# A change to a kernel

A Trainium2 kernel in raw Bass. Each change is traced through the code before it is run; then its result is given, and at the end why.

## The inputs

From the reference program:

~~~python
D_MODEL = 1024
BATCH = 1
SEQ = 512
DEPTH = 1
CHUNK = 64
Q_BLOCK = 128
CONV_DIM = D_MODEL // 2
CONV_WIDTH = 3
N_HEADS = 8
NOPE_DIM = 64
ROPE_DIM = 32
V_DIM = 64
Q_LORA = 384
KV_LORA = 256
ROPE_THETA = 10000.0
D_FF = 2816
PLE_DIM = 256
EPS = 1e-6
QK_DIM = NOPE_DIM + ROPE_DIM
SPLIT_SIZES = (CONV_DIM, CONV_DIM, CONV_DIM, Q_LORA, KV_LORA, ROPE_DIM, D_MODEL, D_MODEL)
N_IN = CONV_DIM * 3 + Q_LORA + KV_LORA + ROPE_DIM + 2 * D_MODEL
DEPTH_2 = 2
N_MIXERS = 3
EXPAND = 2
D_INNER = EXPAND * D_MODEL
GLA_HEADS = 4
GLA_DK = D_MODEL // GLA_HEADS
GLA_DV = D_INNER // GLA_HEADS
GLA_RANK = 16
GLA_GATE_NORM = 16.0
GLA_CHUNK = 64
DSA_HEADS = 16
DSA_HEAD_DIM = D_INNER // DSA_HEADS
IDX_HEADS = 8
IDX_DIM = 64
TOPK_MAX = 256
ATTN_SCALE = DSA_HEAD_DIM ** -0.5
INDEX_SCALE = (IDX_HEADS ** -0.5) * (IDX_DIM ** -0.5)
CONV_WIDTH_2 = 31
ROPE_THETA_2 = 500000.0
DSA_ROT_DIM = DSA_HEAD_DIM // 4
IDX_ROT_DIM = IDX_DIM // 4
ALPHA = (2 * DEPTH_2) ** 0.25
NORM_EPS = 1e-5
def setup_inputs(seed=0):
    out = dict(first_inputs(seed))
    for name, value in second_inputs(seed + 1).items():
        if name != "x":
            out[name + "_2"] = value
    return out
def setup_inputs(seed=0):
    import zlib
    import numpy as np
    out = dict(_drawn_inputs(seed))
    spreads = {}
    factors = {'g_q_lat': 8.0,
     'g_kv_lat': 7.359,
     'b_ffn_conv': 7.149,
     'gla_b_a_2': 7.194,
     'gla_gn_g_2': 8.0}
    for name, (base, spread) in spreads.items():
        noise = np.random.default_rng([zlib.crc32(name.encode()), seed]).standard_normal(out[name].shape)
        drawn = base * np.exp(spread * noise) if base else spread * noise
        out[name] = __import__('jax').numpy.asarray(drawn.astype(out[name].dtype))
    for name, factor in factors.items():
        out[name] = (out[name] * factor).astype(out[name].dtype)
    return out
~~~

## The kernel

This version passes the check below. Parts that the changes do not touch are left out, as marked.

~~~python
import numpy as np
from contextlib import ExitStack
import concourse.bass as bass
from concourse import mybir
F32 = mybir.dt.float32
F32R = mybir.dt.float32r
I32 = mybir.dt.int32
U32 = mybir.dt.uint32
ACT = mybir.ActivationFunctionType
ALU = mybir.AluOpType
P = 128
T = 512
QT = T // P
D = 1024
KD = D // P
# ... lines 16 to 27 left out
GH, GDK, GDV, GRANK = 4, 256, 512, 16
# ... lines 29 to 73 left out
def gla_set(kind, p):
    if kind == "g":
        return [f"g{b}_{p}" for b in GLA_BLOCKS]
    return [f"{x}_{p}" for x in {"v": ("v0", "v1", "v2", "v3"), "k": ("q0", "k0", "q1", "k1"), "y": ("y0", "y1", "y2", "y3")}[kind]]
# ... lines 78 to 84 left out
def index_groups():
    parts = ((0, 3), (3, 6), (6, KD))
    pairs = [(q, x) for q in range(1, QT) for x in range(IH)]
    return [(n // 3, *parts[n % 3], pairs[2 * n:2 * n + 2]) for n in range(len(pairs) // 2)]
# ... lines 89 to 114 left out
CONST_COLS = [("ident", P), ("ones", T), ("mla_bias", T), ("causal", T), ("tri", P), ("reset", T),
# ... lines 116 to 124 left out
class Steps:
    def __init__(self, sem, names, n=1):
        self.sem, self.names, self.n = sem, names, n
        self.per = len(names)
        self.credit = max(self.per, 1)
        self.total = self.credit + n * self.per
        self.next = 0
    def at(self, name, i=0):
        return i * self.per + (self.credit + self.names.index(name) + 1)
    def done(self, ins, name):
        assert self.names[self.next] == name, (self.names[self.next], name)
        self.next = (self.next + 1) % self.per
        ins.then_inc(self.sem, 1)
def q_span(j):
    start = sum(T - (P * m + CHUNK) for m in range(j))
    return start, T - (P * j + CHUNK)
GLA_BANK = [(5, 0), (6, 0), (6, q_span(1)[1]), (5, q_span(0)[1])]
GLA_PACK = [sum(T - P * m for m in range(j)) for j in range(QT)]
GLA_AT = sum(T - P * m for m in range(QT))
def build(nc, ins, out):
    ctx = ExitStack()
    with ctx:
# ... lines 147 to 159 left out
        fbuf = eb[:, 8:16, :]
        r2 = sb("r2", [P, 32 * T], F32R)
        fx = sb("fx", [P, 12, T], F32)
# ... lines 163 to 167 left out
        ps = [ctx.enter_context(nc.psum_tensor(f"bank{b}", [P, T], F32)) for b in range(8)]
# ... lines 169 to 173 left out
        ident, ones = const("ident"), const("ones")[:, 0:P]
        rs, acc, sq = fx[:, 0, :], fx[:, 1, :], fx[:, 2, :]
        def pair(at, n, x=r2):
# ... lines 177 to 189 left out
        p_hi, p_lo = pair(24, 2)
        p_early_hi, p_early_lo = pair(0, 2)
# ... lines 192 to 210 left out
        INDEX_BANKS = (0, 1, 3, 4, 5, 6)
# ... lines 212 to 248 left out
        S = {}
# ... lines 250 to 253 left out
        stage("start", 1,
              [f"{a}{m}" for m in M8 for a in ("hi", "sq")] + ["sqrt", "sin", "abs"],
              [f"{a}{m}" for m in M8 for a in ("lo", "acc") if (a, m) != ("acc", 0)]
              + ["rs", "pos", "ang0", "turn", "whole", "red1", "red2", "red3", "clip"],
              ["sum"])
        LB = range(5)
        stage("lat", 1,
              [f"sq{b}" for b in LB[:4]] + ["sqrt_q", "sq4", "hi0", "hi1", "hi2", "sqrt_kv", "hi3", "hi4", "cos"],
# ... lines 262 to 265 left out
        stage("attn", 1,
              ["qf_0", "k0h", "k1h", "kh_0", "qh_0"] + [f"vh{t}" for t in V4] + sum([attn_period(ATTN_ACT, p) for p in range(NH // 2)], []),
              ["k0l", "k1l", "sw_0", "ss_0", "qc_0", "qa_0", "kl_0", "ct_0", "ql_0"] + [f"vl{t}" for t in V4]
              + sum([attn_period(ATTN_DVE, p) for p in range(NH // 2)], []),
              ["q_0"] + sum([attn_period(ATTN_PE, p) for p in range(NH // 2)], []))
        stage("mix", KD // 2,
# ... lines 272 to 278 stand in the diff
              ["rs"] + [x for m in range(0, KD, 2) for x in [f"{a}{m + n}" for n in range(2) for a in ("sc", "h")] + [f"lo{m}", f"lo{m + 1}"]] + ["rs2"],
              ["e0", "sum", "e1", "root", "e2"] + [f"r{m}" for m in M8] + ["row2"])
        for half in (0, 1):
            stage(f"up{half}", HJ, ["g0", "ge", "v0", "hi"],
                  ["g", "g1", "g2", "v", "v1", "v2", "pr", "lo"], [])
            if half == 0:
                stage("rope", 1, ["sin", "abs", "cos", "ph0", "ph1"],
                      ["pos", "ang0", "ang1", "turn", "whole", "red1", "red2", "red3", "clip", "quarter", "sin0", "sin1", "pl0", "pl1"], [])
# ... lines 287 to 293 stand in the diff
              ["rs"] + res_pairs(["sc", "h"], "lo"), ["e4", "sum", "e5", "root", "e6"])
        stage("ple1", 1, ["g0", "g1", "sq0", "g2", "sq1", "g3", "sq2", "sq3"] + [f"{a}{m}" for m in range(4, KD) for a in ("g", "sq")],
              ["e0", "e1", "e2", "v1", "e3", "v2", "v3"] + [f"{a}{m}" for m in range(4, KD - 1) for a in "ev"] + [f"e{KD - 1}"], [])
        stage("res3", 1, ["sqrt"] + res_pairs(["hi"], "t"), ["rs"] + res_pairs(["sc", "h"], "lo"), ["sum", "root"])
        QK = ["q0", "q1", "k0", "k1"]
# ... lines 299 to 320 left out
        for p in range(GH):
            first, inner, last, n = p == 0, 0 < p < GH - 1, p == GH - 1, p + 1
# ... lines 323 to 325 left out
            gla_act += gla_names(p, *["z3", "z0"] * last, *[f"osq{b}" for b in GLA_BLOCKS])
# ... lines 327 to 335 left out
            if first:
                gla_dve += gla_names(n, *VL) + gla_scan_dve(1, n) + gla_names(n, "m1qt", "l1qt", "m1kt") + gla_names(p, "y0")
                gla_dve += gla_names(n, "l1kt", "m1ks") + gla_names(p, "y1") + gla_names(n, "l1ks") + gla_names(p, "y2") + gla_queries_dve(1, n)
                gla_dve += gla_names(p, "y3") + gla_names(n, "l1qj") + gla_names(p, "y4", "y5") + gla_scan_dve(0, n + 1) + gla_names(p, "y6", "y7")
            elif inner:
                gla_dve += gla_names(n, "l1qt", "m1kt", "l1kt", "m1ks", "l1ks") + gla_queries_dve(1, n) + gla_names(n, "vl0", "vl1", "vl2")
                gla_dve += gla_names(p, "y0") + gla_names(n, "l1qj") + gla_names(p, "y1") + gla_names(n, "vl3") + gla_names(p, "y2")
                gla_dve += gla_scan_dve(0, n + 1) + gla_names(p, "y3", *["y4", "y5", "y6", "y7"] * (n < GH - 1))
            else:
                gla_dve += gla_names(p - 1, "y4", "y5", "y6", "y7")
# ... lines 346 to 351 left out
            else:
                gla_pe += gla_names(p - 1, *Y[2:])
        stage("gla", 1, gla_act, gla_dve, gla_pe)
        def ln_stage(name):
# ... lines 356 to 362 stand in the diff
            first = ["g0", "g1", "hi0", "g2", "hi1", "t0", "g3", "hi2", "t1", "hi3", "t2", "t3"]
            late = [x for m in range(4, KD) for x in (f"g{m}", f"hi{m}", f"t{m}")]
            if t:
                stage(name, 1, first + late,
# ... lines 367 to 378 left out
        for g, (n, first, end, tiles) in enumerate(index_groups()):
# ... lines 380 to 393 left out
        stage("dsa", 1, dsa_act,
              sum([dsa_slot(DSA_DVE, n) + [f"ol_{x}" for x in dsa_late(n - DH + 3)] for n in range(-3, DH)], []),
              sum([dsa_slot(DSA_PE, n) for n in range(-2, DH)], []))
        ln_stage("ln2")
        ple_stage("ple3", False)
        ORDER = ["start", "lat", "attn", "mix", "wo", "res1", "up0", "rope", "down0", "up1", "down1", "res2",
                 "ple1", "res3", "gla_a", "gla", "ln1", "ple2", "idx", "dsa", "ln2", "ple3"]
        value_rows, weight_rows = fx[:, 2, :], fx[0:IH, 1, :]
        LN_BANKS = {"ln1": (4, 5, 6, 3), "ln2": (5, 6, 7, 2)}
        def ln_column(n):
            return st[:, 32 + 4 * n:36 + 4 * n]
        ln_half, ln_total, ln_squares = fx[:, 0, :], fx[:, 1, :], fx[:, 2, :]
# ... lines 406 to 410 left out
        def ln_square(m):
            return fx[:, 3 + m % 2, :]
# ... lines 413 to 416 left out
        def enter(eng, who, name, others=("act", "dve", "pe"), after=None, drained=True):
            k = ORDER.index(name)
            if k:
                before = S[after or ORDER[k - 1]][who]
                eng.wait_ge(before.sem, before.total)
# ... lines 422 to 433 left out
        def _(sp):
# ... lines 435 to 460 left out
            def load_index_keys(r):
                keys, weights = U0["idx"] + 2, U0["idx"] + 5
                blocks = raw[:, r, :].rearrange("p (k n) -> p k n", n=P)
                sp.dma_start(blocks[:, :, ID:ID + IH], ins["weights"][weights].rearrange("p (k n) -> p k n", n=P)[:, :, 0:IH]).then_inc(wi_in, 16)
                sp.wait_ge(wi_in, 16)
                sp.dma_start(blocks[:, :, 0:ID], ins["weights"][keys].rearrange("p (k n) -> p k n", n=P)[:, :, 0:ID]).then_inc(landed[r], 16)
# ... lines 467 to 477 left out
            for i, name in enumerate(("positions", "positions_2")):
# ... lines 479 to 505 left out
            def load_round(k):
                for u in range(k * RAW, (k + 1) * RAW):
                    sp.wait_ge(split_ready, u - RAW + 1)
                    load_from(U0["res1"] - 1 if u == U0["res2"] else u - 1 if U0["up0"] <= u < U0["res2"] else u - 2, u % RAW)
            load_rounds(first, U0["up0"] // RAW)
            load_round(U0["up0"] // RAW)
            load_rounds(U0["up0"] // RAW + 1, U0["res2"] // RAW, 1)
            load_round(U0["res2"] // RAW)
            load_rounds(U0["res2"] // RAW + 1, gla_first)
# ... lines 515 to 530 left out
            for who in ("act", "dve", "pe"):
                sp.wait_ge(end[who].sem, end[who].total)
            sp.wait_ge(out_sem, 16 * KD)
        @block.gpsimd
        def _(pool):
            values = [attn_unit("V0"), attn_unit("V1")]
            heads = [attn_unit(f"h{n}") for n in range(NH)]
            def missing(u):
                return sum(x % RAW == u % RAW and u > x for x in values)
            def split(u, r, free, w=8 * P):
# ... lines 541 to 546 left out
                pool.tensor_scalar(hi, raw[:, r, 0:w], 1.0, 0.0, ALU.mult, ALU.add).then_inc(hi_ready, 1)
# ... lines 548 to 566 left out
        def _(pe):
            def split_mm(o, ah, al, bh, bl, start, stop, skip=False):
                pe.matmul(o, ah, bh, start=start, stop=False, skip_group_check=skip)
                pe.matmul(o, ah, bl, start=False, stop=False, skip_group_check=skip)
                return pe.matmul(o, al, bh, start=False, stop=stop, skip_group_check=skip)
            def blocks(o, s, kbs, xh, xl, stop=True, start=True):
                for n, (kb, k) in enumerate(kbs):
                    mm = split_mm(o, w_hi[:, s, kb], w_lo[:, s, kb], xh[:, k], xl[:, k],
                                  start and n == 0, stop and n == len(kbs) - 1)
                return mm
            def unit(u, parity, bank, xh=op_hi, xl=op_lo):
                pe.wait_ge(split_ready, u + 1)
                blocks(ps[bank][:, :], parity, [(k, k) for k in range(8)], xh, xl).then_inc(unit_done, 1)
            def full_sum(bank, x=acc):
                return pe.matmul(ps[bank][:, :], ones, x, start=True, stop=True)
            def row_sum(bank, column, *tiles):
                for t in range(QT):
                    for n, x in enumerate(tiles):
# ... lines 585 to 590 stand in the diff
                return mm
            def blockwise(u0, before, units=range(4)):
                d = S[before]["dve"]
                for c in units:
                    pe.wait_ge(split_ready, u0 + c + 1)
# ... lines 596 to 606 left out
            z.done(full_sum(4), "sum")
# ... lines 608 to 611 left out
            blocks(ps[5][:, :], 0, [(k, k) for k in range(6)], op_hi, op_lo, stop=False)
            pe.wait_ge(d.sem, d.at("acc2"))
            z.done(row_sum(4, 0, acc), "sum_q")
            blocks(ps[5][:, :], 0, [(k, k) for k in range(6, KD)], op_hi, op_lo, start=False).then_inc(unit_done, 1)
# ... lines 616 to 618 left out
            blocks(ps[6][:, :], 1, [(k, k) for k in range(4)], op_hi, op_lo, stop=False)
            pe.wait_ge(d.sem, d.at("acc4"))
            z.done(row_sum(4, 0, fx[:, 9, :]), "sum_kv")
            blocks(ps[6][:, :], 1, [(k, k) for k in range(4, 6)], op_hi, op_lo, start=False, stop=False)
            pe.wait_ge(d.sem, d.at("rs_kv"))
            z.done(row(ps[4], ln_column(4)), "root_kv")
            blocks(ps[6][:, :], 1, [(k, k) for k in range(6, KD)], op_hi, op_lo, start=False).then_inc(unit_done, 1)
            lat_d = d
            a, d, z = enter(pe, "pe", "attn", ())
            def conv_unit(n, first, end):
# ... lines 629 to 637 left out
                mm = blocks(ps[1 + n % 2][:, :], u % 2, [(k, k) for k in range(first, end)], op_hi, op_lo, end == 8, first == 0)
                if end == 8:
                    mm.then_inc(unit_done, 1)
            def mix_gate(n, first, end):
# ... lines 642 to 648 left out
                mm = blocks(ps[n][:, :], u % 2, [(k, k) for k in range(first, end)], op_hi, op_lo, end == 8, first == 0)
                if end == 8:
                    mm.then_inc(unit_done, 1)
            def mla_query(n):
# ... lines 653 to 658 left out
                z.done(blocks(ps[0][:, :], u % 2, [(k, k) for k in range(3)], qn_hi, qn_lo), f"q_{n}")
            def mla_key(n):
# ... lines 661 to 663 left out
                blocks(ps[0][:, :], attn_unit(f"h{n}") % 2, [(3 + k, k) for k in range(2)], kvn_hi, kvn_lo).then_inc(unit_done, 1)
# ... lines 665 to 751 left out
            def mix_out(u, s, m):
                pe.wait_ge(split_ready, u + 1)
                blocks(ps[4 * m + 2][:, :], s, [(k, k) for k in range(4)], ya_hi, ya_lo)
                blocks(ps[4 * m + 3][:, :], s, [(4 + k, k) for k in range(4)], ob_hi, ob_lo).then_inc(unit_done, 1)
# ... lines 756 to 777 left out
            for m in range(KD):
                u = U0["wo"] + m
                pe.wait_ge(split_ready, u + 1)
                if m >= 2:
                    pe.wait_ge(a.sem, a.at(f"sq{m - 2}"))
                if m:
                    unit(u, u % 2, m % 2, mix_hi, mix_lo)
                else:
# ... lines 786 to 794 stand in the diff
                    mm.then_inc(unit_done, 1)
            wo_a, wo_d = a, d
            a, d, z = enter(pe, "pe", "res1", (), drained=False)
# ... lines 798 to 807 stand in the diff
                pe.wait_ge(a.sem, a.at(f"e{m - 2}"))
                ple_part("res1", m, m, p_early_hi, p_early_lo)
            def square_row(m):
                pe.wait_ge(a.sem, a.at(f"sq{m}"))
                x = fx[:, (2, 11)[m % 2], :]
                for t in range(QT):
                    mm = pe.matmul(ps[5][:, t:t + 1], x[:, t * P:(t + 1) * P], ones[:, 0:1], start=m == 0 and t == 0, stop=m == KD - 1,
                                   skip_group_check=True)
# ... lines 816 to 838 left out
            pe.wait_ge(a.sem, a.at(f"sq{KD - 2}"))
            blocks(ps[4][:, :], u % 2, [(k, k) for k in range(3)], op_hi, op_lo, stop=False)
            pe.wait_ge(d.sem, d.at("rs2"))
            z.done(row(ps[6], ln_column(3)), "row2")
            blocks(ps[4][:, :], u % 2, [(k, k) for k in range(3, KD)], op_hi, op_lo, start=False).then_inc(unit_done, 1)
            res1_a = a
            for half in (0, 1):
# ... lines 846 to 848 left out
                if half:
                    for n in range(2):
                        unit(u + n, (u + n) % 2, 4 + n)
                    with pe.Fori(0, (HJ - 1) // 2) as i:
                        for e in range(2):
                            blk = i * 2 + (1 + e)
                            for n, x in enumerate("gv"):
                                pe.wait_ge(d.sem, d.at("pr" if x == "g" else "lo", blk - 2))
                                unit(blk * 2 + (u + n), (u + n) % 2, (4 if e else 6) + n)
                else:
# ... lines 859 to 863 left out
                    for blk in range(4, HJ):
                        for n, x in enumerate("gv"):
# ... lines 866 to 910 left out
            def res_blockwise(u, a, d, embedded):
                for c in range(4):
                    s = (u + c) % 2
                    pe.wait_ge(split_ready, u + c + 1)
                    for kk in range(2):
# ... lines 916 to 919 left out
                                pe.wait_ge(a.sem, a.at(f"e{4 + m}"))
                            pe.matmul(ps[m][:, :], w_hi[:, s, 4 * kk + m], op_hi[:, k], start=k == 0, stop=False)
                            pe.matmul(ps[m][:, :], w_lo[:, s, 4 * kk + m], op_hi[:, k], start=False, stop=False)
                        pe.wait_ge(d.sem, d.at(f"lo{k}"))
                        for m in range(4):
                            mm = pe.matmul(ps[m][:, :], w_hi[:, s, 4 * kk + m], op_lo[:, k], start=False, stop=k == KD - 1)
                    mm.then_inc(unit_done, 1)
            down_a, down_d = a, d
            a, d, z = enter(pe, "pe", "res2", (), drained=False)
            pe.wait_ge(split_ready, U0["res2"] + 1)
            rope_d = S["rope"]["dve"]
# ... lines 931 to 940 stand in the diff
                pe.wait_ge(a.sem, a.at(f"e{m + 2}"))
                ple_part("res2", m + 4, m, p_hi, p_lo)
            enter(pe, "pe", "ple1", ())
            res_blockwise(U0["ple1"], a, d, True)
            for m in range(4, KD):
                if m in (4, 7):
                    pe.wait_ge(a.sem, a.at("k6" if m == 4 else "k7"))
                unit(U0["ple1"] + m, m % 2, m)
# ... lines 949 to 961 stand in the diff
            a, d, z = enter(pe, "pe", "gla_a", ())
            u = U0["gla_a"]
            res_blockwise(u, res3_a, res3_d, False)
            unit(u + 4, 0, 4)
            pe.wait_ge(d.sem, d.at("al"))
            pe.wait_ge(split_ready, u + 6)
            for m in range(KD):
                if m >= 4:
                    pe.wait_ge(d.sem, d.at(f"mn{m - 4}"))
                mm = blocks(ps[4 + (m + 1) % 4][:, :], 1, [(m, 0)], ga_hi, ga_lo)
# ... lines 972 to 981 left out
            def gla_gate(b, p):
                if p == 0:
                    pe.wait_ge(gla_d.sem, gla_d.at(f"mn{4 + (3, 0, 1, 2).index(b)}"))
                    bank = 4 + (b + 2) % 4
                else:
                    bank = b
# ... lines 988 to 994 left out
                unit(u, u % 2, bank)
# ... lines 996 to 1019 left out
            def gla_products(b, p):
# ... lines 1021 to 1026 left out
                for j in range(QT):
# ... lines 1028 to 1031 left out
                    bank, o = GLA_BANK[j]
                    mm = split_mm(ps[bank][:, o:o + n], ks_h[:, t], ks_l[:, t], qj_h[:, q0:q0 + n], qj_l[:, q0:q0 + n],
# ... lines 1034 to 1050 left out
            def gla_project(p, first=0, end=KD):
# ... lines 1052 to 1055 left out
                for m in range(first, end):
# ... lines 1057 to 1061 left out
                    bank = (7, 0, 1, 2)[m % 4]
# ... lines 1063 to 1066 left out
                    elif m < 4:
                        if p < GH - 1:
                            pe.wait_ge(d.sem, d.at(f"vl{bank}_{p + 1}"))
                        else:
                            pe.wait_ge(d.sem, d.at(f"y{m + 4}_{p - 1}"))
                    else:
                        pe.wait_ge(yd.sem, yd.at(f"y{m - 4}{name}"))
                        if p == GH - 2:
                            pe.wait_ge(a.sem, a.at(f"osqrt_{p + 1}" if bank == 7 else f"z{bank}_{p + 1}"))
                    for k in GLA_ORDER:
                        if m == 0:
                            pe.wait_ge(d.sem, d.at(f"ol{k}_{p}"))
                        mm = blocks(ps[bank][:, :], u % 2, [(4 * (m % 2) + k, k)], oh, ol, k == GLA_ORDER[-1], k == GLA_ORDER[0])
# ... lines 1080 to 1083 left out
            def first_mean(name):
                d, z = S[name]["dve"], S[name]["pe"]
                pe.wait_ge(d.sem, d.at("s1"))
                z.done(full_sum(LN_BANKS[name][2], ln_half), "row")
                z.done(row_sum(LN_BANKS[name][3], 0, ln_half), "part")
            def ln_rows(name):
                a, d, z = S[name]["act"], S[name]["dve"], S[name]["pe"]
                def project(m):
# ... lines 1092 to 1096 left out
                    elif m == 2:
                        pe.wait_ge(d.sem, d.at("y7"))
                        pe.wait_ge(a.sem, a.at("s2n"))
                    mm = blocks(ps[m % 3][:, :], (U0[name] + c) % 2, [(2 * (m % 4) + n, n) for n in range(2)], p_hi, p_lo)
                    if m % 4 < 3:
                        z.done(mm, f"e{m}")
                    else:
                        mm.then_inc(unit_done, 1)
# ... lines 1105 to 1118 stand in the diff
                z.done(row(ln_mean, ln_column(1)), "mean")
                pe.wait_ge(d.sem, d.at("rs"))
                z.done(row(ln_rs, ln_column(4)), "root")
                project(6)
                project(7)
# ... lines 1124 to 1217 left out
            blocks(ps[2][:, :], (u + 6) % 2, [(k, k) for k in range(KD)], x2_hi, x2_lo).then_inc(unit_done, 1)
            def index_gate(n, first, end):
# ... lines 1220 to 1222 left out
                mm = blocks(ps[7 if n % 2 else 2][:, :], dsa_unit(f"z{n}") % 2, [(k, k) for k in range(first, end)], x2_hi, x2_lo,
# ... lines 1224 to 1227 left out
            for g, (gate, first, end, tiles) in enumerate(index_groups()):
# ... lines 1229 to 1251 left out
            def dsa_projection(n, first, end):
# ... lines 1253 to 1256 left out
                mm = blocks(ps[n % 2][:, :], dsa_unit(f"p{n}") % 2, [(k, k) for k in range(first, end)], x2_hi, x2_lo, end == 8, first == 0)
# ... lines 1258 to 1296 left out
            def dsa_out(pair, c, first=0, end=8):
# ... lines 1298 to 1300 left out
                for b in range(first, end):
                    m, k = b // 4, 4 * c + b % 4
                    bank = (0, 3)[pair % 2] + m
# ... lines 1304 to 1314 left out
                    mm = split_mm(ps[bank][:, :], w_hi[:, u % 2, b], w_lo[:, u % 2, b], oz_hi(k), oz_lo(k), k == 0, k == DH - 1)
# ... lines 1316 to 1371 left out
        def _(act):
# ... lines 1373 to 1398 left out
            sqs = sweep((2, 11))
            for m in M8:
                act.wait_ge(x_in[m // 2] if m else x_first, 16)
                a.done(act.activation(op_hi[:, m], h[:, m], ACT.Copy, scale=gcol("g_mix_pre", m)), f"hi{m}")
                if m >= 3:
                    act.wait_ge(d.sem, d.at(f"acc{m - 2}"))
                a.done(act.activation(sqs(m) if m else ps[7][:, :], h[:, m], ACT.Square), f"sq{m}")
            act.wait_ge(cst_in, 16)
            act.wait_ge(z.sem, z.at("sum"))
# ... lines 1408 to 1564 left out
            act.wait_ge(z.sem, z.at("sum"))
# ... lines 1566 to 1582 left out
            for half in (0, 1):
# ... lines 1584 to 1610 left out
                if half == 0:
# ... lines 1612 to 1625 left out
                    act.wait_ge(ra.sem, ra.total)
# ... lines 1627 to 1633 left out
            def res_root(bank):
                act.wait_ge(z.sem, z.at("sum"))
# ... lines 1636 to 1720 left out
            def gla_gate(b, p):
# ... lines 1722 to 1726 left out
                bank = b if p else 4 + (b + 2) % 4
# ... lines 1728 to 1816 left out
            for p in range(GH):
                first, inner, last = p == 0, 0 < p < GH - 1, p == GH - 1
# ... lines 1819 to 1864 left out
            def layer_norm(name, k, n):
# ... lines 1866 to 1889 left out
                act.wait_ge(d.sem, d.at("var"))
# ... lines 1891 to 1932 left out
            for b in range(5):
# ... lines 1934 to 1937 left out
                bank = ps[INDEX_BANKS[b]]
# ... lines 1939 to 2035 left out
        def _(dve):
# ... lines 2037 to 2040 left out
            def add(steps, name, o, x, y):
                steps.done(dve.tensor_tensor(o, x, y, ALU.add), name)
# ... lines 2043 to 2046 left out
            def at(tile, i):
                return tile[:, bass.ds(i, 1), :].rearrange("p a t -> p (a t)")
# ... lines 2049 to 2095 left out
            sqs = sweep((2, 11))
            for m in M8:
                sync(a, f"hi{m}")
                stt(d, f"lo{m}", op_lo[:, m], h[:, m], gcol("g_mix_pre", m), op_hi[:, m].bitcast(F32), ALU.mult, ALU.subtract)
                if m:
                    sync(a, f"sq{m}")
                    if m > 1:
                        sync(d, f"acc{m - 1}")
                    add(d, f"acc{m}", acc if m == KD - 1 else ps[7][:, :], ps[7][:, :], sqs(m))
            sync(a, "sqrt")
            d.done(dve.reciprocal(rs, rs), "rs")
# ... lines 2107 to 2112 left out
            def scaled(b):
                dve.wait_ge(unit_done, U0["lat"] + max(b, 3) + 1)
                mul(d, f"z{b}" if b < 5 else "kr", lat[:, b] if b < 5 else fx[:, 8, :], ps[b if b < 4 else b + 1][:, :], rs)
# ... lines 2116 to 2125 left out
            sync(S["start"]["dve"], "rs")
            for b in LB[:3]:
                scaled(b)
            for b in (1, 2):
                sync(a, f"sq{b}")
                if b == 2:
                    sync(d, "acc1")
                add(d, f"acc{b}", acc if b == 2 else ps[7][:, :], ps[7][:, :], fx[:, (2, 11)[b - 1], :])
# ... lines 2134 to 2142 left out
            add(d, "acc4", fx[:, 9, :], ps[3][:, :], fx[:, 2, :])
# ... lines 2144 to 2162 left out
            add(d, "kr_rot", kr, kr, tmp)
            mul(d, "rs2", rs_square, rs, rs)
# ... lines 2165 to 2187 left out
            def mla_mask(q, n):
# ... lines 2189 to 2192 left out
                d.done(dve.tensor_tensor_reduce(out=mla_probs(q), in0=ps[3 + q % 2][:, 0:P * (q + 1)],
                                                in1=const("mla_bias")[:, T - P * (q + 1):T], scale=-MLA_SCALE,
                                                scalar=3.0e38, op0=ALU.add, op1=ALU.min, accum_out=st[:, 40 + q:41 + q]), f"m{q}_{n}")
# ... lines 2196 to 2208 left out
            def conv_scaled(step, j):
# ... lines 2210 to 2215 left out
                mul(d, f"{step}_{j}", {"ct": conv_a, "cc": conv_c, "cb": conv_b}[step], ps[1 + n % 2][:, :],
                    {"ct": rs_square, "cc": conv_a, "cb": rs}[step])
            def conv_tap(n, j):
                sync(a if n == 1 else d, f"cy{n - 1}_{j}")
                stt(d, f"cy{n}_{j}", conv_y[:, n:T], conv_c[:, 0:T - n], gcol("conv_a_w", j + (2 - n) * JC), conv_y[:, n:T],
                    ALU.mult, ALU.add)
# ... lines 2222 to 2282 left out
            def mix_column(i, m, x, gate_a, gate_b, both):
# ... lines 2284 to 2286 left out
                mul(d, f"ga{x}", ga, ps[4 * m][:, :], rs)
                dve.wait_ge(unit_done, u + gate_b)
                mul(d, f"gb{x}", gb, ps[4 * m + 1][:, :], rs)
# ... lines 2290 to 2295 left out
                add(d, f"mx{x}", ga, ga, gb)
# ... lines 2297 to 2300 left out
            with dve.Fori(1, KD // 2) as i:
                for m, x in enumerate("ab"):
                    mix_column(i, m, x, 3 * m + 1, 3 * m + 2, 3 * m + 3)
            def split_p(a, d, o_hi=p_hi, o_lo=p_lo):
                for n in range(2):
                    sync(a, f"ph{n}")
# ... lines 2307 to 2317 stand in the diff
                    sync(a, f"sq{m - 2}")
                stt(d, f"sc{m}", res_tile(m), fbuf[:, m], gcol("g_mix_post", m), ps[6][:, :], ALU.mult, ALU.mult)
                sync(d, f"sc{m}")
                add(d, f"h{m}", res_tile(m), res_tile(m), h[:, m])
            def res1_low(m):
# ... lines 2323 to 2325 left out
            d.done(dve.reciprocal(ln_column(4), ln_column(4)), "rs")
# ... lines 2327 to 2334 left out
            for half in (0, 1):
                name = f"up{half}"
                a, d, z = enter(dve, "dve", name)
                def ffn_block(i, ready, banks):
                    for n, x in enumerate("gv"):
# ... lines 2340 to 2342 left out
                        mul(d, x, c[:, :], c[:, :], rs)
                        sync(a, f"{x}0", i)
                        stt(d, f"{x}1", y[:, 1:T], c[:, 0:T - 1], gcol("conv_ffn_w", blk + 2 * JF), y[:, 1:T], ALU.mult, ALU.add)
                        sync(d, f"{x}1", i)
                        stt(d, f"{x}2", y[:, 2:T], c[:, 0:T - 2], gcol("conv_ffn_w", blk), y[:, 2:T], ALU.mult, ALU.add)
# ... lines 2348 to 2372 left out
                if half:
                    def down_sum(m):
                        dve.wait_ge(unit_done, U0[name] + 3 * (m // 2) + 2 + m % 2)
                        add(d, f"f{m}", fbuf[:, m], fbuf[:, m], ps[m % 4][:, :])
                    def down_squares(m):
# ... lines 2378 to 2389 stand in the diff
                stt(d, f"sc{m}", tile(m), f[:, m], gcol(g, m), spread, ALU.mult, ALU.mult)
                sync(d, f"sc{m}")
                add(d, f"h{m}", tile(m), tile(m), h[:, m])
            def res_low(m, tile):
                sync(a, f"hi{m}")
                lo(d, f"lo{m}", op_lo[:, m], tile(m), op_hi[:, m])
            a, d, z = enter(dve, "dve", "res2", ())
            sync(a, "sqrt")
            d.done(dve.reciprocal(ln_column(4), ln_column(4)), "rs")
            sync(z, "root")
            for m in range(0, KD, 2):
                res_sum(m, fbuf, "g_ffn_post", ps[6][:, :], res_tile, "k")
                res_sum(m + 1, fbuf, "g_ffn_post", ps[6][:, :], res_tile, "k")
# ... lines 2403 to 2408 left out
            def ple1_squares(m):
                sync(a, f"sq{m}")
                if m > 1:
                    sync(d, f"v{m - 1}")
                add(d, f"v{m}", ps[0][:, :] if m < KD - 2 else acc, sqs(m), sqs(0) if m == 1 else ps[0][:, :])
# ... lines 2414 to 2426 left out
            d.done(dve.reciprocal(ln_column(4), ln_column(4)), "rs")
# ... lines 2428 to 2439 left out
            for m in M8:
                sync(a, f"ab{m}")
                d.done(dve.tensor_scalar(gate_low(m), ps[4 + (m + 1) % 4][:, :], gcol("gla_b_a_2", m), 0.0, ALU.add, ALU.min), f"mn{m}")
# ... lines 2443 to 2452 left out
            def gla_scans(b, p):
# ... lines 2454 to 2461 left out
                d.done(dve.tensor_tensor_scan(g64, const("reset"), g, 0.0, ALU.mult, ALU.add), f"s64{b}_{p}")
                d.done(dve.tensor_tensor_scan(gl, const("ones"), g, 0.0, ALU.mult, ALU.add), f"sgl{b}_{p}")
# ... lines 2464 to 2503 left out
            def gla_weights(p):
# ... lines 2505 to 2511 left out
                for j in range(QT):
                    o = GLA_PACK[j]
                    q0, n = q_span(j)
                    bank, c = GLA_BANK[j]
                    sync(d, f"ad{j}_{p}")
                    d.done(dve.tensor_copy(atf[0:CHUNK, o + CHUNK:o + P], ps[bank][0:CHUNK, c:c + CHUNK]), f"ac{j}_{p}")
                    if j < QT - 1:
                        d.done(dve.tensor_copy(atf[:, o + P:o + T - j * P], ps[bank][:, c + CHUNK:c + n]), f"ao{j}_{p}")
# ... lines 2520 to 2522 left out
            def gla_square_sums(p):
                for n, b in enumerate(GLA_BLOCKS):
# ... lines 2525 to 2532 left out
            def gla_inverse(p):
                sync(a, f"osqrt_{p}")
                d.done(dve.reciprocal(rs, rs), f"ors_{p}")
            def gla_normalised(b, p):
                sync(d, f"ors_{p}")
                sync(d, f"on{b}_{p}")
                mul(d, f"oz{b}_{p}", gla_tile(b), gla_tile(b), rs)
# ... lines 2540 to 2543 left out
            def gla_add(m, p):
# ... lines 2545 to 2548 left out
                add(d, f"y{m}_{p}", fbuf[:, m], fbuf[:, m], ps[(7, 0, 1, 2)[m % 4]][:, :])
# ... lines 2550 to 2654 left out
            def layer_norm(name, k, ready, bank):
                a, d, z = enter(dve, "dve", name, ())
                total, squares, mean = (ps[b][:, :] for b in LN_BANKS[name][0:3])
                def project(m):
# ... lines 2659 to 2662 left out
                    add(d, f"y{m}", fbuf[:, m], fbuf[:, m], ps[bank(m)][:, :])
                def sum_up(m):
                    sync(d, f"y{m}")
                    if m == 1:
                        add(d, "s1", ln_half, fbuf[:, 0], fbuf[:, 1])
                        return
                    sync(d, f"s{m - 1}")
                    add(d, f"s{m}", total if m < 6 else ln_total, fbuf[:, m], ln_half if m == 2 else total)
                def centre(m):
                    sync(z, "row")
                    sync(d, f"y{m}")
                    if m >= 2:
                        sync(a, f"sq{m - 2}")
                    stt(d, f"c{m}", ln_centred(m), mean, -1.0 / (2 * P), fbuf[:, m], ALU.mult, ALU.add)
                def square_up(m):
# ... lines 2678 to 2684 stand in the diff
                sum_up(1)
                project(2)
                sum_up(2)
                centre(0)
# ... lines 2689 to 2691 left out
                square_up(1)
# ... lines 2693 to 2695 left out
                square_up(2)
# ... lines 2697 to 2699 left out
                square_up(3)
# ... lines 2701 to 2703 left out
                square_up(4)
                centre(5)
                square_up(5)
                centre(6)
# ... lines 2708 to 2713 stand in the diff
                sync(d, "mu")
                sync(a, "s2n")
                d.done(dve.tensor_tensor(off, mu, half, ALU.subtract), "dl")
                sync(d, "dl")
                mul(d, "dd", off, off, off)
                sync(z, "squares")
                sync(d, "dd")
                stt(d, "var", var, squares[:, 0:QT], 1.0 / D, off, ALU.mult, ALU.subtract)
                def shifted(m):
                    if m == 0:
                        sync(z, "mean")
                    d.done(dve.tensor_tensor(fbuf[:, m], fbuf[:, m], ln_mean, ALU.subtract), f"a{m}")
                def scaled(m):
# ... lines 2727 to 2729 left out
                    stt(d, f"b{m}", ln_scaled(m), fbuf[:, m], gcol("ln_g_2", k * KD + m), ln_rs, ALU.mult, ALU.mult)
                def low(m):
                    sync(a, f"hi{m}")
                    stt(d, f"lo{m}", op_lo[:, m], ln_scaled(m), gcol("ln_b_2", k * KD + m), op_hi[:, m].bitcast(F32), ALU.add, ALU.subtract)
                sync(a, "sqrt")
                d.done(dve.reciprocal(root, root), "rs")
# ... lines 2736 to 2750 left out
            def ple_sum(m, o):
                sync(d, f"e{m}")
                add(d, f"h{m}", o, ps[m][:, :], h[:, m])
# ... lines 2754 to 2790 left out
            for n, rows in enumerate(half_rows):
                lo(d, f"kil{n}", ki_lo[rows], ps[INDEX_BANKS[4]][0:ID, :], ki_hi[0:ID])
            def index_scored(n, q, x):
# ... lines 2794 to 2798 left out
                else:
                    sync(d, f"sc{q}{x - 1}")
                    stt(d, f"sc{q}{x}", s, rel, wt, s, ALU.mult, ALU.add)
            def index_causal(q):
                s = fx[:, 3 + q, q * P:(q + 1) * P]
                sync(d, f"sc{q}{IH - 1}")
                add(d, f"ca{q}", s, s, const("causal")[:, T - P:T])
# ... lines 2806 to 2817 left out
            for g, (gate, first, end, tiles) in enumerate(index_groups()):
# ... lines 2819 to 2853 left out
            def dsa_mask(q, n):
# ... lines 2855 to 2857 left out
                d.done(dve.tensor_tensor_reduce(out=dsa_probs(q), in0=ps[3 + q % 2][:, 0:P * (q + 1)], in1=bias, scale=-DSA_SCALE,
                                                scalar=3.0e38, op0=ALU.add, op1=ALU.min, accum_out=st[:, 40 + q:41 + q]), f"m{q}_{n}")
# ... lines 2860 to 2920 left out
        at = 0
# ... lines 2922 to 2930 left out
        for at, c, n in pieces:
# ... lines 2932 to 2971 left out
        first = half * HJ
# ... lines 2973 to 3078 left out
~~~

## The check

Each version is built for the chip and then run in the instruction-level simulator with its race detector on. The run must end, and the outputs must be finite and agree with the reference within bounds. A version can fail by a data race, a semaphore race, a deadlock, NaN or inf, wrong values, a read of memory that it has not written, or a refusal by the build. The simulator fills memory that was never written with NaN and refuses most reads of bytes that still belong to an earlier tile. The race detector takes semaphore waits and drains, with what follows from them, as order. Queue order serves between TensorE's matmuls and transposes, except in the row-tile case below; on another engine it does not order a compute instruction's write after an earlier compute instruction's read, whatever the distance. It also counts as data races, when nothing orders them, two engines on one PSUM bank and 32-partition quadrant, reads included; two matmuls from different row tiles of one tiling mode into one bank and quadrant; and two Pool instructions in which different Q7 cores both read or both write the same 16 partitions, the cores being counted from each operand's start partition. A wait on an engine's compute instruction covers its earlier compute instructions. Most reads of SBUF or PSUM bytes last written under another tensor's name are refused, padding included.

## Change 1, to the kernel above

~~~diff
--- before.py
+++ after.py
@@ -272,7 +272,7 @@
               sum([[f"sa{x}", f"sb{x}", f"hi{x}"] for x in "ab"], []),
               sum([[f"{a}{x}" for a in ("ga", "gb", "ma", "mb", "mx", "lo")] for x in "ab"], []), [])
         stage("wo", 1, ["ph0", "ph1"] + [f"{a}{m}" for m in range(KD - 1) for a in ("f", "sq")] + [f"sq{KD - 1}", f"f{KD - 1}"],
-              ["pl0", "pl1"] + [f"v{m}" for m in range(1, KD - 1)], [])
+              ["pl0", "pl1"] + [f"v{m}" for m in range(1, KD)], [])
         stage("res1", 1, ["e0", "sqrt", "e1", "hi0", "e2", "e3", "hi1"]
               + [x for m in range(0, KD, 2) for x in ([f"hi{m}", f"hi{m + 1}"] if m else []) + [f"{a}{m + n}" for n in range(2) for a in ("k", "sq")]]
               + ["sqrt2", "row2"],
@@ -287,7 +287,7 @@
                 stage("down0", 2, [f"f{m}" for m in range(4)], [], [])
             else:
                 stage("down1", 1, [f"sq{m}" for m in M8],
-                      ["f0", "f1", "v1"] + [f"{a}{m}" for m in range(2, KD - 2) for a in "fv"] + [f"f{KD - 2}", f"v{KD - 2}", f"f{KD - 1}"], [])
+                      ["f0", "f1", "v1"] + [f"{a}{m}" for m in range(2, KD - 2) for a in "fv"] + [f"f{KD - 2}", f"v{KD - 2}", f"f{KD - 1}", f"v{KD - 1}"], [])
         def res_pairs(first, later):
             return [x for m in range(0, KD, 2) for x in [f"{a}{m + n}" for n in range(2) for a in first] + [f"{later}{m}", f"{later}{m + 1}"]]
         stage("res2", 1, ["e4", "sqrt", "e5", "hi0", "e6", "e7", "hi1", "k0", "k1"] + res_pairs(["hi"], "k")[4:],
@@ -356,7 +356,7 @@
             stage(name, 1, ["ph0", "ph1", "s2n"] + [f"sq{m}" for m in M8] + [f"e{m}" for m in range(4)] + ["sqrt", "e4", "e5", "hi0", "e6", "hi1", "e7", "h0", "h1"]
                   + [f"{a}{m}" for m in range(2, KD) for a in ("hi", "h")],
                   ["pl0", "pl1", "y0", "y1", "s1", "y2", "s2", "c0", "y3", "s3", "c1", "v1", "y4", "s4", "c2", "v2", "c3", "y5", "s5", "v3", "c4",
-                   "y6", "s6", "v4", "c5", "v5", "c6", "y7", "c7", "v6", "mu", "dl", "dd", "var", "rs", "a0", "a1", "b0", "b1"]
+                   "y6", "s6", "v4", "c5", "v5", "c6", "y7", "c7", "v6", "v7", "mu", "dl", "dd", "var", "rs", "a0", "a1", "b0", "b1"]
                   + [x for m in M8 for x in [f"lo{m}"] + ([f"a{m + 2}", f"b{m + 2}"] if m < KD - 2 else [])],
                   ["y0", "y2", "row", "part", "y4", "y6", "e0", "e1", "total", "e2", "squares", "e4", "e5", "mean", "root", "e6"])
         def ple_stage(name, t):
@@ -585,6 +585,11 @@
                         mm = pe.matmul(ps[bank][:, column + t:column + t + 1], x[:, t * P:(t + 1) * P], ones[:, 0:1],
                                        start=n == 0, stop=n == len(tiles) - 1)
                 return mm
+            def column_sum(bank, x, first, last):
+                for t in range(QT):
+                    mm = pe.matmul(ps[bank][:, t:t + 1], x[:, t * P:(t + 1) * P], ones[:, 0:1], start=first and t == 0, stop=last,
+                                   skip_group_check=True)
+                return mm
             def row(out, column):
                 for t in range(QT):
                     mm = pe.matmul(out[:, t * P:(t + 1) * P], column[:, t:t + 1].to_broadcast([P, P]), ident, start=True, stop=True)
@@ -786,9 +791,11 @@
                     blocks(ps[0][:, :], u % 2, [(k, k) for k in range(KD - 1)], mix_hi, mix_lo, stop=False)
                     pe.wait_ge(mix_d.sem, mix_d.at("lob", mix_last))
                     blocks(ps[0][:, :], u % 2, [(KD - 1, KD - 1)], mix_hi, mix_lo, start=False).then_inc(unit_done, 1)
-            def ple_part(name, m, bank, xh, xl):
+            def ple_part(name, m, bank, xh, xl, parts=range(2)):
                 z, u = S[name]["pe"], U0[name]
-                mm = blocks(ps[bank][:, :], u % 2, [(2 * (m % 4) + n, n) for n in range(2)], xh, xl)
+                mm = blocks(ps[bank][:, :], u % 2, [(2 * (m % 4) + n, n) for n in parts], xh, xl, 1 in parts, 0 in parts)
+                if 1 not in parts:
+                    return
                 if m % 4 < 3:
                     z.done(mm, f"e{m}")
                 else:
@@ -798,10 +805,10 @@
             pe.wait_ge(split_ready, U0["res1"] + 1)
             pe.wait_ge(wo_d.sem, wo_d.at("pl1"))
             ple_part("res1", 0, 2, p_early_hi, p_early_lo)
-            pe.wait_ge(wo_d.sem, wo_d.at(f"v{KD - 2}"))
-            pe.wait_ge(wo_a.sem, wo_a.at(f"sq{KD - 1}"))
-            z.done(row_sum(5, 0, acc, fx[:, 11, :]), "sum")
-            ple_part("res1", 1, 3, p_early_hi, p_early_lo)
+            ple_part("res1", 1, 3, p_early_hi, p_early_lo, (0,))
+            pe.wait_ge(wo_d.sem, wo_d.at(f"v{KD - 1}"))
+            z.done(row_sum(5, 0, acc), "sum")
+            ple_part("res1", 1, 3, p_early_hi, p_early_lo, (1,))
             pe.wait_ge(d.sem, d.at("rs"))
             z.done(row(ps[6], ln_column(4)), "root")
             for m in (2, 3):
@@ -931,10 +938,11 @@
             pe.wait_ge(rope_d.sem, rope_d.at("pl1"))
             pe.wait_ge(down_d.sem, down_d.at(f"f{KD - 2}"))
             ple_part("res2", 4, 2, p_hi, p_lo)
-            pe.wait_ge(down_d.sem, down_d.at(f"v{KD - 2}"))
-            pe.wait_ge(down_a.sem, down_a.at(f"sq{KD - 1}"))
-            z.done(row_sum(5, 0, acc, fx[:, 11, :]), "sum")
-            ple_part("res2", 5, 3, p_hi, p_lo)
+            pe.wait_ge(down_d.sem, down_d.at(f"f{KD - 1}"))
+            ple_part("res2", 5, 3, p_hi, p_lo, (0,))
+            pe.wait_ge(down_d.sem, down_d.at(f"v{KD - 1}"))
+            z.done(row_sum(5, 0, acc), "sum")
+            ple_part("res2", 5, 3, p_hi, p_lo, (1,))
             pe.wait_ge(d.sem, d.at("rs"))
             z.done(row(ps[6], ln_column(4)), "root")
             for m in (2, 3):
@@ -949,13 +957,9 @@
             ple_a, ple_d = S["ple1"]["act"], S["ple1"]["dve"]
             a, d, z = enter(pe, "pe", "res3", (), drained=False)
             pe.wait_ge(ple_d.sem, ple_d.at(f"v{KD - 2}"))
-            for n, x in enumerate((acc, fx[:, 11, :])):
-                if n:
-                    pe.wait_ge(ple_a.sem, ple_a.at(f"sq{KD - 1}"))
-                for t in range(QT):
-                    mm = pe.matmul(ps[4][:, t:t + 1], x[:, t * P:(t + 1) * P], ones[:, 0:1], start=n == 0 and t == 0, stop=n == 1,
-                                   skip_group_check=True)
-            z.done(mm, "sum")
+            column_sum(4, acc, True, False)
+            pe.wait_ge(ple_a.sem, ple_a.at(f"sq{KD - 1}"))
+            z.done(column_sum(4, fx[:, 11, :], False, True), "sum")
             pe.wait_ge(d.sem, d.at("rs"))
             z.done(row(ps[5], ln_column(4)), "root")
             res3_a, res3_d = a, d
@@ -1105,14 +1109,15 @@
                 pe.wait_ge(d.sem, d.at("pl1"))
                 pe.wait_ge(d.sem, d.at("y6"))
                 project(0)
+                pe.wait_ge(d.sem, d.at("s6"))
+                column_sum(3, ln_total, True, False)
                 project(1)
                 pe.wait_ge(d.sem, d.at("y7"))
-                z.done(row_sum(3, 0, ln_total, fbuf[:, KD - 1]), "total")
+                z.done(column_sum(3, fbuf[:, KD - 1], False, True), "total")
                 project(2)
                 project(3)
-                pe.wait_ge(d.sem, d.at("v6"))
-                pe.wait_ge(a.sem, a.at("sq7"))
-                z.done(row_sum(LN_BANKS[name][1], 0, ln_squares, ln_square(KD - 1)), "squares")
+                pe.wait_ge(d.sem, d.at("v7"))
+                z.done(row_sum(LN_BANKS[name][1], 0, ln_squares), "squares")
                 project(4)
                 project(5)
                 pe.wait_ge(d.sem, d.at("mu"))
@@ -2307,11 +2312,11 @@
                     lo(d, f"pl{n}", o_lo[:, n], p_raw[n], o_hi[:, n])
             a, d, z = enter(dve, "dve", "wo")
             split_p(a, d, p_early_hi, p_early_lo)
-            for m in range(1, KD - 1):
+            for m in range(1, KD):
                 sync(a, f"sq{m}")
                 if m > 1:
                     sync(d, f"v{m - 1}")
-                add(d, f"v{m}", ps[3][:, :] if m < KD - 2 else acc, sqs(m), sqs(0) if m == 1 else ps[3][:, :])
+                add(d, f"v{m}", ps[3][:, :] if m < KD - 1 else acc, sqs(m), sqs(0) if m == 1 else ps[3][:, :])
             a, d, z = enter(dve, "dve", "res1", ())
             def res1_sum(m):
                 if m >= 2:
@@ -2378,12 +2383,13 @@
                         sync(a, f"sq{m}")
                         if m > 1:
                             sync(d, f"v{m - 1}")
-                        add(d, f"v{m}", ps[6][:, :] if m < KD - 2 else acc, sqs(m), sqs(0) if m == 1 else ps[6][:, :])
+                        add(d, f"v{m}", ps[6][:, :] if m < KD - 1 else acc, sqs(m), sqs(0) if m == 1 else ps[6][:, :])
                     down_sum(0)
                     for m in range(1, KD - 1):
                         down_sum(m)
                         down_squares(m)
                     down_sum(KD - 1)
+                    down_squares(KD - 1)
             def res_sum(m, f, g, spread, tile, kept):
                 if m >= 2:
                     sync(a, f"{kept}{m - 2}")
@@ -2678,7 +2684,7 @@
                     sync(a, f"sq{m}")
                     if m > 1:
                         sync(d, f"v{m - 1}")
-                    add(d, f"v{m}", squares if m < 6 else ln_squares, ln_square(m), ln_square(0) if m == 1 else squares)
+                    add(d, f"v{m}", squares if m < KD - 1 else ln_squares, ln_square(m), ln_square(0) if m == 1 else squares)
                 split_p(a, d)
                 project(0)
                 project(1)
@@ -2708,6 +2714,7 @@
                 project(7)
                 centre(7)
                 square_up(6)
+                square_up(7)
                 sync(z, "total")
                 half, mu, off, var, root = (ln_column(n) for n in range(5))
                 d.done(dve.tensor_scalar(mu, ln_sums[:, 0:QT], 1.0 / D, None, ALU.mult), "mu")
~~~

### Trace

1. The diff, hunk by hunk.
 - Stage lists: `wo` DVE gains `v7` (`range(1, KD)`), `down1` DVE ends with `v7`, and the layer norm DVE list gets `v7` after `v6`.
 - `column_sum(bank, x, first, last)`: a new helper, four one-column matmuls per call into columns 0 to 3 of a bank.
 - `ple_part` takes `parts`, so one bank group of two blocks can be issued in halves; the first half signals nothing.
 - res1 PE: half 0 of part 1 (bank 3) is issued before the wait on `v7`; "sum" becomes `row_sum(5, 0, acc)`; half 1 follows.
 - res2 PE: a wait on `f7`, then half 0 of part 5 (bank 3), a wait on `v7`, the sum, half 1.
 - res3 PE: the loop becomes two `column_sum` calls in bank 4.
 - ln PE: "total" is split in two in bank 3; "squares" reads `ln_squares` only.
 - DVE `wo`, `down1` and ln: the final add moves to m = 7 and goes to `acc` or `ln_squares`; the PSUM accumulator (banks 3, 6, `squares`) now lives until `v7` reads it.

2. Step names. `Steps.done` asserts order. DVE `wo` emits pl0, pl1 from `split_p`, then v1 to v7: 2 + 7 names, matching. `down1`: f0, then f1 v1 ... f6 v6, then f7 and v7; the list is f0, f1, v1, f2 v2 ... f5 v5, f6, v6, f7, v7. Layer norm: centre(7), square_up(6), square_up(7), then mu: c7, v6, v7, mu. The assertion holds in all three.

3. res3. Old loop: start on n = 0 and t = 0, stop on n = 1. New calls: `first=True, last=False`, then `first=False, last=True`. The starts fall on the same matmul, the stops on the same four, and the waits on `v6` and `sq7` keep their places. `mm` of the second call carries "sum". The sequence is identical.

4. Layer norm bank 3. Does the early `column_sum(3, ln_total, ...)` overwrite "part" in ln1, which also sits in bank 3, before its reader? The reader's line is left out, but ACT's list places `s2n` ahead of sq0, and DVE's "mu" path uses the result of `s2n`. DVE emits c4 before s6, and `centre(4)` syncs `sq2`, which follows `s2n` on ACT. The PE wait on `s6` thus covers `s2n`. In ln2, `dsa_out` uses banks (0,3)[pair%2] + m, so y6 would be the reader of bank 3 and y7 of bank 4; `s6` syncs `y6`, so that read is over. `project(1)` between the two halves goes to bank 1, so the open group in bank 3 keeps its bits. The second half adds on columns 0 to 3 after `y7`. Because `first and t == 0` clears the bank's bits once, columns 1 to 3 of the first half overwrite; the Trainium skill's PSUM page states that rule for a matmul without the first flag. The values come out as before.

5. Layer norm squares. `v7` reads `squares` (bank 5 or 6) and `ln_square(7)`, after sync on `sq7` and `v6`, and writes `ln_squares`, fx slot 2. PE waits on `v7` and then writes columns of that same bank, whose last read is `v7`. Closed by that wait.

6. res2. Half 0 of part 5 targets bank 3. `down_sum(7)` reads `ps[7 % 4]`, bank 3, and the new `pe.wait_ge(down_d.sem, down_d.at("f7"))` stands before the half. The square accumulator there is `ps[6]`, untouched until "root", which waits on `rs`. Row sum in bank 5 does not disturb bank 3's open group. Half 1 has start False and stop True, and `z.done(mm, "e5")` comes only in that half since half 0 returns early. In order.

7. res1. The same move, with a different accumulator. Lines in order on PE: wo units m = 0 to 7 into banks 0 and 1, with waits only on `split_ready`, `sq{m-2}` and mix's `lob`; then
 `pe.wait_ge(wo_d.sem, wo_d.at("pl1"))`,
 `ple_part("res1", 0, 2, ...)`,
 `ple_part("res1", 1, 3, p_early_hi, p_early_lo, (0,))`,
 and only then `pe.wait_ge(wo_d.sem, wo_d.at("v7"))`.
 Half 0 runs `blocks(ps[3], ..., start=True)`: three matmuls over the whole of bank 3, all 512 columns.
 DVE in `wo`: `add(d, f"v{m}", ps[3][:, :] if m < KD - 1 else acc, sqs(m), sqs(0) if m == 1 else ps[3][:, :])`. So v1 to v6 write bank 3, and v2 to v7 read it. Question: does anything before half 0 order it after v7?

8. Candidates for that order. `pl1` is DVE's second step of `wo`, ahead of v1: with a credit of 9 its value is 11, while v7 is 18. It covers none of the adds. `enter(pe, "pe", "res1", (), drained=False)` names no other engine. `split_ready` for res1's first unit comes from Pool, whose slot was freed by `unit_done` of the wo unit two before; that does not name DVE's adds. The last wo unit waits on `sq5`, an ACT step; ACT's own reuse waits on the square tiles could at most tie sq5 to v3, nothing near v7.
 The dependency runs the other way: `v7` syncs `sq7`, ACT's square of the wo unit 7 output in bank 1, which follows that unit's `unit_done`. PE issues unit 7, then part 0, then half 0, without waiting on sq7.

9. Schedule by hand. PE finishes unit 7; ACT still has to square it, and v7 needs sq7 afterwards. Meanwhile PE has one six-matmul part before the bank 3 matmul with start True. v7's read of `ps[3]` has no path from or to that matmul, and v6's read and write likewise have none. The write replaces the sum of squares, and it is PE against VectorE on bank 3, all quadrants. The Trainium skill's PSUM page asks for semaphore guarding by bank and quadrant. Before the diff, the `v6` wait (v6 being the last reader then) stood ahead of this part; the hunk moves half of the part above the replaced wait. The fault follows from the printed lines on every schedule, as no wait exists.

10. Weighing. Layer norm, res2 and res3 close on `s6`, `v7`, `f7` and identical flags. The res1 half into bank 3 is left unordered against DVE's `v` adds. Wrong values could follow from the clobbered sum, but the detector meets the unordered pair first. The forecast is a data race on PSUM bank 3 between TensorE and VectorE around v6 and v7 of `wo`.

Verdict before the run: it fails with a data race (chance of passing: 4 in 100).

### Result

The version failed with a data race.

~~~text
PsumBankConflict: PSUM bank conflict (core 0): PE WRITE(bank3) and the earlier DVE WRITE(bank3) both use PSUM bank 3, partitions 0-31, and nothing orders them: the earlier instruction is DVE instruction #319 and engine PE is only synchronized with DVE instructions through #316.
Prior Instruction I-12287 : DVE TensorTensor wait:S[dve_wo]>=16 out=[dt.float32@bank3_set:[[512, 128], [1, 512]]] in=[dt.float32@fx_set+1024:[[6144, 128], [1, 512]], dt.float32@bank3_set:[[512, 128], [1, 512]]] op=AluOpType.add  update:S[dve_wo]++1
Current Instruction I-2500 :  PE Matmult out=[dt.float32@bank3_set:[[512, 128], [1, 512]]] in=[dt.float32r@r2_set:[[16384, 128], [1, 512]], dt.float32r@w_hi_set+256:[[2048, 128], [1, 128]]] start_tensor_calc=True stop_tensor_calc=False tile_size=(128, 128) tile_position=(0, 0) 
~~~

## Trying a fix

Steps 7 to 9 found this fault: DVE #319 is `v6` of `wo` (it waits on `dve_wo` 16, which is `v5`), and PE's I-2500 opens part 1 in bank 3. Moving the sum of squares to bank 6 keeps the early half, which a wait on `v7` would lose.

~~~diff
--- before.py
+++ after.py
@@ -2317,5 +2317,5 @@
                 if m > 1:
                     sync(d, f"v{m - 1}")
-                add(d, f"v{m}", ps[3][:, :] if m < KD - 1 else acc, sqs(m), sqs(0) if m == 1 else ps[3][:, :])
+                add(d, f"v{m}", ps[6][:, :] if m < KD - 1 else acc, sqs(m), sqs(0) if m == 1 else ps[6][:, :])
             a, d, z = enter(dve, "dve", "res1", ())
             def res1_sum(m):
~~~

PE then owns bank 3 alone at this point. Bank 6 last served `mix`, whose final `lob` PE awaits in `wo` unit 0, so `sq1` orders `v1` after it. The `root` write to bank 6 follows `rs`, and PE has already waited on `v7`. Counts and names do not change. The remaining risk is an unprinted access to bank 6 during `wo`, or a fault that the first one hid; `down1` already sums in bank 6 before the same kind of `root`. Chance of passing: 88 in 100.

The patched version passed the check.

The run confirms that the patch cures the fault: the early half keeps its place above the `v7` wait, no wait is added, and nothing of the change is given up. The forecast's account of bank 6 in `mix` and `wo` rests partly on left-out lines; the pass supports it. The splits in res2, res3 and the layer norm passed only together with the rest, and the patched version was not run on a chip.

## Why change 1 failed

The deciding rule, in the check's statement and in the Trainium skill's PSUM page alike, is that two engines on one bank and 32-partition quadrant need ordering. Before the change the wait on `v6`, then the last add to read bank 3, stood ahead of the whole of part 1 and protected it.

A chip is likely harmed too: overlapping accesses raise `PSUM_COLLISION`, and the start=True matmul can replace the sum that v7 still has to read. Not run on a chip.

The trace in hindsight. The forecast was right, by the right cause, and steps 7 to 9 decided it. The doubt in step 8, whether ACT's reuse of the square tiles ties sq5 to v3, rested on left-out ACT lines; "through #316" likely agrees with it. Step 8's remark on Pool and `split_ready`, and step 4's reading of ln2's banks, also rested partly on left-out lines. The patched version keeps the splits of steps 3 to 6 unchanged and passes, so the simulator found no fault in those.

To carry over. When part of a matmul group is moved above a wait, list every other engine's last read and write of its PSUM bank, and check that a wait still standing before the moved part covers them, directly or through other waits; if none does, add one or give the two uses different banks.
